# A change to a kernel

A Trainium2 kernel in Tile. Each change is traced through the code before it is run; then its result is given, and at the end why.

## The inputs

From the reference program:

~~~python
D_MODEL = 1024
BATCH = 1
SEQ = 256
DEPTH = 2
N_MIXERS = 2
N_A = (DEPTH + 1) // N_MIXERS
N_B = DEPTH // N_MIXERS
S5_WIDTH = D_MODEL
S5_GROUP = 16
S5_GROUPS = S5_WIDTH // S5_GROUP
S5_STATE = 64
S5_CHUNK = 128
S5_DT_MIN = 1e-3
S5_DT_MAX = 1e-1
N_HEADS = 8
HEAD_DIM = D_MODEL // N_HEADS
ATTN_WIDTH = N_HEADS * HEAD_DIM
MOBA_BLOCK = 256
MOBA_TOPK = 3
Q_BLOCK = 128
ROPE_THETA = 500000.0
ROT_DIM = HEAD_DIM // 4
D_FF = 2816
MACARON_WEIGHT = 0.5
EPS = 1e-6
GRID_W = 64
HEAD_DIM_2 = 64
ROPE_THETA_2 = 10000.0
NEG_INF = -1e30
A_HEADS = 8
A_KV_HEADS = 2
B_HEADS = 8
B_BRANCHES = ((128, 1), (512, 4), (2048, 16))
NUM_BUCKETS = 32
REL_MAX_DISTANCE = 1024
C_HEADS = 16
C_Q_RANK = 256
C_KV_RANK = 128
C_NOPE_DIM = 64
C_ROPE_DIM = 32
C_V_DIM = 64
D_FF_2 = 4 * D_MODEL
A_Q_W = A_HEADS * HEAD_DIM_2
A_KV_W = A_KV_HEADS * HEAD_DIM_2
B_W = B_HEADS * HEAD_DIM_2
AB_IN_W = A_Q_W + 2 * A_KV_W + 3 * B_W
AB_OUT_IN = A_Q_W + B_W
C_QK_DIM = C_NOPE_DIM + C_ROPE_DIM
def setup_inputs(seed=0):
    out = dict(first_inputs(seed))
    for name, value in second_inputs(seed + 1).items():
        if name != "x":
            out[name + "_2"] = value
    return out
def setup_inputs(seed=0):
    import zlib
    import numpy as np
    out = dict(_drawn_inputs(seed))
    spreads = {}
    factors = {'ffn_norm': 3.06,
     'mix_norm': 4.856,
     's5_a_re': 8.0,
     'moba_q_norm': 8.0,
     'moba_k_norm': 8.0,
     'norm_mix_g_2': 7.587,
     'norm_mlp_g_2': 2.716,
     'a_q_norm_g_2': 8.0,
     'a_k_norm_g_2': 8.0,
     'rel_bias_2': 3.854,
     'c_q_norm_g_2': 8.0,
     'c_kv_norm_g_2': 8.0,
     'final_norm_g_2': 2.713}
    for name, (base, spread) in spreads.items():
        noise = np.random.default_rng([zlib.crc32(name.encode()), seed]).standard_normal(out[name].shape)
        drawn = base * np.exp(spread * noise) if base else spread * noise
        out[name] = __import__('jax').numpy.asarray(drawn.astype(out[name].dtype))
    for name, factor in factors.items():
        out[name] = (out[name] * factor).astype(out[name].dtype)
    return out
~~~

## The kernel

This version passes the check below. Parts that the changes do not touch are left out, as marked.

~~~python
import heapq
from bisect import insort
from contextlib import contextmanager
import numpy as np
import concourse.bass as bass
import concourse.bacc as bacc
import concourse.tile as tile
from concourse import mybir
from concourse.masks import make_identity
F32 = mybir.dt.float32
F32R = mybir.dt.float32r
I32 = mybir.dt.int32
AF = mybir.ActivationFunctionType
ALU = mybir.AluOpType
AX = mybir.AxisListType
PSUM = bass.MemoryType.PSUM
MUL, ADD, SUB = ALU.mult, ALU.add, ALU.subtract
P = 128
T = 256
DM = 1024
KD = DM // P
FF = 2816 // P
FF2 = 4096 // P
EPS = 1e-6
# ... lines 25 to 31 stand in the diff
NORMS = ["ffn0", "ffn1", "ffn2", "ffn3", "s5", "moba", "ab", "mla", "mlp0", "mlp1", "final"]
HEAD, CRIT, FILL, LATE, BACK = range(5)
class VTile:
    def __init__(self, slot, make, shape, dt, bank=False, rank=None):
        self.slot, self.make, self.bank, self.rank = slot, make, bank, rank
        self.shape, self.dt = tuple(shape), dt
        self.free = int(np.prod(shape[1:]))
        self.grain = 1 if self.free <= 512 else 16
        self.acc = []
        self.users = 0
        self.real = None
        self.const = False
class View:
# ... lines 45 to 51 left out
    def rearrange(self, pat, **k):
        return self._on("rearrange", pat, **k)
    def unsqueeze(self, i):
        return self._on("unsqueeze", i)
    def to_broadcast(self, s):
        return self._on("to_broadcast", s)
    def bitcast(self, d):
        return self._on("bitcast", d)
    def raw(self, fn):
        return View(self.t, self.ap, self.path + ((fn, (), {}),))
# ... lines 62 to 66 left out
    def region(self):
        t, ap = self.t, list(self.ap.ap)
        off = self.ap.offset
        p0, f0 = divmod(off, t.free)
# ... lines 71 to 75 left out
        mask = 0
        for i in np.unique(idx // t.grain):
            mask |= 1 << int(i)
        return p0, p1, mask
# ... lines 80 to 92 left out
    def __init__(self, after=(), space=None, dram=False):
        self.after, self.space, self.dram = after, space, dram
# ... lines 95 to 155 left out
    def pool(self, name, after=(), **k):
# ... lines 157 to 252 left out
        left = {}
# ... lines 254 to 452 left out
class Net:
    def __init__(self, A, phases):
        self.A, self.phases = A, phases
# ... lines 456 to 467 left out
    def sb(self, tag, shape, dt=F32, bufs=1, pool=None):
        return self.r.tile(pool or self.pn, tag, shape, dt, bufs)
    def ps(self, bank):
        return self.r.tile("ps", "ps", [P, 512], bank=bank)
# ... lines 472 to 479 left out
        self.xs = [self.xc[:, :, i, :] for i in range(2)]
# ... lines 481 to 483 left out
        self.r_bc = c("r_bc", [P, T])
        self.rh_bc = c("rh_bc", [P, T])
        self.ident = c("ident", [P, P])
# ... lines 487 to 493 left out
        ps = self.ps(7)
# ... lines 495 to 505 left out
    def W(self, name, i):
        w = (name, i)
        if w not in self.w:
# ... lines 509 to 512 left out
            raw = r.tile("raw", "raw", [P, PIECE], rank=("raw", w))
# ... lines 514 to 538 left out
    def mm(self, cls, *w):
        for x in w:
            self.W(*x)
        n = len(self.r.ops)
        with self.r.group(cls):
            yield
        if w:
            self.r.ops[n].w = list(w)
    def wblk(self, w, b, n=P):
        return tuple(x[:, b * P:b * P + n] for x in self.W(*w))
    def mm3(self, out, w, x, start, stop):
        mm = self.E["P"].matmul
        mm(out, lhsT=w[0], rhs=x[0], start=start, stop=False, skip_group_check=True)
        mm(out, lhsT=w[0], rhs=x[1], start=False, stop=False, skip_group_check=True)
        mm(out, lhsT=w[1], rhs=x[0], start=False, stop=stop, skip_group_check=True)
    def mm2(self, out, w, x, start, stop):
        mm = self.E["P"].matmul
        x = x.rearrange("p g t -> p (g t)")
        both = lambda: mm(out, lhsT=w[0], rhs=x, start=start, stop=stop, skip_group_check=True)
        if not stop:
            both()
        mm(out[:, 0:T], lhsT=w[1], rhs=x[:, 0:T], start=False, stop=False, skip_group_check=True)
        if stop:
            both()
    def tok_mm(self, ps, x, k, t, w, o, n, start, stop):
        mm = self.E["P"].matmul
        xh, xl = (v[:, k, t * P:(t + 1) * P] for v in x)
        wh, wl = (v[:, o:o + n] for v in w)
        mm(ps, lhsT=xh, rhs=wh, start=start, stop=False, skip_group_check=True)
        mm(ps, lhsT=xh, rhs=wl, start=False, stop=False, skip_group_check=True)
        mm(ps, lhsT=xl, rhs=wh, start=False, stop=stop, skip_group_check=True)
    def xk(self, k):
        return [x[:, k, :] for x in self.xs]
    def split(self, hi, lo, src, scale=None):
        S, V = self.E["S"], self.E["V"]
        if scale is None:
            S.activation(hi, src, AF.Copy)
            V.tensor_tensor(lo, src, hi.bitcast(F32), op=SUB)
        else:
            S.activation(hi, src, AF.Copy, scale=scale)
            V.scalar_tensor_tensor(lo, src, scale, hi.bitcast(F32), op0=MUL, op1=SUB)
    def post_h(self, m, nxt):
        if nxt is None:
            return
        S, V, G = (self.E[e] for e in "SVG")
        h = self.h[:, m, :]
        g = self.gains[:, NORMS.index(nxt), m:m + 1]
        self.nsq = self.nsq % KD + 1
        if nxt != "final":
            self.split(self.xs[0][:, m, :], self.xs[1][:, m, :], h, g)
        if self.nsq == 1:
            G.tensor_tensor(self.sq, h, h, op=MUL)
        else:
            s = self.sb("sqk", [P, T], bufs=2, pool="wk")
            if nxt == "final" and self.nsq == KD:
                V.tensor_tensor(s, h, h, op=MUL)
                self.sq_last = s
            else:
                G.tensor_tensor(s, h, h, op=MUL)
# ... lines 598 to 604 stand in the diff
            for t in range(2):
                PE.matmul(ps[:, t:t + 1], lhsT=self.sq[:, t * P:(t + 1) * P], rhs=self.ones, start=True, stop=not final)
                if final:
                    PE.matmul(ps[:, t:t + 1], lhsT=self.sq_last[:, t * P:(t + 1) * P], rhs=self.ones, start=False, stop=True)
        ms = self.sb("ms", [P, 2], bufs=2, pool="wk")
        V.tensor_scalar(ms, ps[:, 0:2], 1.0 / DM, EPS, op0=MUL, op1=ADD)
        G.tensor_tensor(self.r_col, ms, self.mhalf[:, 0:2], op=ALU.pow)
        if bcast:
            ps = self.ps(bank)
            with self.r.group(CRIT):
# ... lines 615 to 620 stand in the diff
            S.activation(self.rh_bc, ps[:, 0:T], AF.Copy, scale=0.5)
    def table(self, func, after):
        with self.r.at(HEAD):
            self.E["S"].activation(self.sb("tab", [P, 1], pool="wk"), after[:, 0:1], func)
    def lead_mm(self, ph, outs):
        ko = self.korder
        n = len(outs)
        for k in ko:
            if ph == self.phases[0]:
                self.W(ph, k * n // 8)
                self.post_h(k, ph)
            for i in range(0, n, 2):
                w = (ph, (k * n + i) // 8)
                with self.mm(FILL, w):
                    for j in (i, i + 1):
                        outs[j](self.wblk(w, (k * n + j) % 8), k)
    def join(self, out, a, b):
        self.E["S"].activation(out, b, AF.Copy)
        self.E["V"].tensor_tensor(out, a, out, op=ADD)
    def blocks(self, n, wide):
        ko = self.korder
        ps, fns = [], []
        for i in range(n):
            if wide or i % 2 == 0:
                t = self.ps(self.bank % self.nmid)
                self.bank += 1
# ... lines 647 to 649 left out
            else:
                o = t[:, (i % 2) * T:(i % 2 + 1) * T]
                ps.append((o, None))
                fns.append(lambda w, k, o=o, f=i % 2 == 0: self.mm3(o, w, self.xk(k), k == ko[0] and f, k == ko[-1]))
        return ps, fns
    def ffn(self, ph, nxt):
        self.phase_pool(ph)
        ko = self.korder
        self.bank, self.nmid = 0, 6
# ... lines 659 to 664 left out
        self.make_r(6)
        for m in range(2):
            self.ev_gate(m, lead[2 * m:2 * m + 2], hid)
        for m in range(2, FF):
            ps, fns = self.blocks(2, wide)
            for q in range(4):
                w = (ph, 2 * m + ko[2 * q] // 4)
                with self.mm(FILL, w):
                    for k in ko[2 * q:2 * q + 2]:
                        for g in range(2):
                            fns[g](self.wblk(w, (2 * k + g) % 8), k)
# ... lines 676 to 679 left out
    def ev_gate(self, m, ps, hid):
        S, V = self.E["S"], self.E["V"]
# ... lines 682 to 693 left out
        V.tensor_tensor(hv, gr, u, op=MUL)
# ... lines 695 to 697 left out
        V = self.E["V"]
        self.phase_pool(ph)
        ko = self.korder
        self.bank, self.nmid = 0, 6
# ... lines 702 to 706 left out
        V.tensor_tensor(r2, self.r_bc, self.r_bc, op=MUL)
# ... lines 708 to 718 left out
    def ev_relu(self, m, ps, hid):
        S = self.E["S"]
# ... lines 721 to 724 left out
        self.split(hid[:, m, 0, :], hid[:, m, 1, :], z)
    def down(self, ph, w0, nk, hid, scale, nxt):
        V = self.E["V"]
        b = 0
        for m in range(KD):
            ps = self.ps(6 + m % 2)
            wide = nxt != "final" or m < KD - 1
            k = 0
            while k < nk:
                n = min(4 - b % 4, nk - k)
                w = (ph, w0 + b // 8)
                with self.mm(FILL, w):
                    for j in range(n):
                        blk, x = self.wblk(w, b % 8 + j), hid[:, k + j]
                        if wide:
                            self.mm2(ps, blk, x, k + j == 0, k + j == nk - 1)
                        else:
                            self.mm3(ps[:, 0:T], blk, (x[:, 0], x[:, 1]), k + j == 0, k + j == nk - 1)
# ... lines 743 to 745 left out
            if wide:
                self.join(t, ps[:, 0:T], ps[:, T:2 * T])
                V.tensor_tensor(t, t, scale, op=MUL)
            else:
                V.tensor_tensor(t, ps[:, 0:T], scale, op=MUL)
            V.tensor_tensor(self.h[:, m, :], self.h[:, m, :], t, op=ADD)
            self.post_h(m, nxt)
    def final(self, ph, nxt):
        V, G, D = (self.E[e] for e in "VGD")
        pb = self.make_r(6, final=True)
        for k in range(0, KD, 2):
            h = self.h[:, k:k + 2]
            if k < 6:
                for i in range(2):
                    V.tensor_tensor(h[:, i], h[:, i], pb, op=MUL)
            else:
                G.tensor_tensor(h, h, self.r_bc.unsqueeze(1).to_broadcast([P, 2, T]), op=MUL)
            D.dma_start(out=self.A["out"][:, k:k + 2], in_=h)
    def s5_prep(self):
        V, G, S, PE, D = (self.E[e] for e in "VGSPD")
        A = self.A
        NJ, NN = 32, 16
        self.r.pool("s5k")
        self.r.pool("s5t")
        keep = lambda tag, shape, dt=F32: self.sb(tag, shape, dt, pool="s5k")
# ... lines 771 to 777 stand in the diff
        D.dma_start(out=par, in_=A["s5_par"])
        D.dma_start(out=pb, in_=A["s5_b"])
        D.dma_start(out=pc, in_=A["s5_c"])
        D.dma_start(out=self.s5_dn, in_=A["s5_d"])
        small = lambda n, k=1: tmp(n, [P, k, NJ])
        tt = lambda e, o, a, b, op: e.tensor_tensor(o, a, b, op=op)
        stt = lambda o, a, s, b, op0, op1: V.scalar_tensor_tensor(o, a, s, b, op0=op0, op1=op1)
        def ts(o, a, s1, op0, s2=None, op1=None):
            if op1 is None:
                V.tensor_scalar(o, a, s1, None, op0=op0)
            else:
# ... lines 789 to 791 left out
        def rnd(o, a, s):
            ts(o, a, s, MUL, MAGIC, ADD)
            ts(o, o, MAGIC, SUB)
        def exp(o, x):
# ... lines 796 to 805 left out
            e = tmp("e", [P, NJ], I32)
            ts(e, n, 127.0, ADD, 8388608.0, MUL)
            tt(V, o, o, e.bitcast(F32), MUL)
# ... lines 809 to 813 left out
        tt(V, th, a_re, dt, MUL)
        exp(mag, th)
        tt(V, th, a_im, dt, MUL)
        n, r, s2 = t1, t2, t3
        e1 = small("e1", 2)
        cs, sn = e1[:, 0], e1[:, 1]
# ... lines 820 to 823 left out
        tt(V, s2, r, r, MUL)
# ... lines 825 to 831 left out
        ts(sn, s2, -1.0 / fact[15], MUL)
        for i in range(13, 1, -2):
            stt(sn, sn, (-1.0) ** (i // 2) / fact[i], s2, ADD, MUL)
        stt(sn, sn, 1.0, r, ADD, MUL)
        sg = th
        rnd(sg, n, 0.5)
        stt(sg, n, 0.5, sg, MUL, SUB)
        tt(V, sg, sg, sg, MUL)
        ts(sg, sg, -8.0, MUL, 1.0, ADD)
        bc2 = lambda x: x.unsqueeze(1).to_broadcast([P, 2, NJ])
        tt(V, e1, e1, bc2(sg), MUL)
        def cmul(o, x, y, u, v):
            tt(V, u, x, bc2(y[:, 0]), MUL)
            tt(V, v, x, bc2(y[:, 1]), MUL)
            tt(V, o[:, 0], u[:, 0], v[:, 1], SUB)
            tt(V, o[:, 1], u[:, 1], v[:, 0], ADD)
# ... lines 848 to 851 left out
        tt(V, lam[1], e1, bc2(mag), MUL)
        tt(V, m2, mag, mag, MUL)
        tt(V, self.s5_m4, m2, m2, MUL)
        cmul(e4[0], e1, e1, u, v)
        cmul(e4[1], e4[0], e4[0], u, v)
        tt(V, lam[2], e4[0], bc2(m2), MUL)
        cmul(lam[3], lam[2], lam[1], u, v)
        tt(V, lam[4], e4[1], bc2(self.s5_m4), MUL)
        num, coef = small("num", 2), small("coef", 2)
        rden = t1
        tt(V, t1, a_re, a_re, MUL)
        tt(V, t2, a_im, a_im, MUL)
        tt(V, t1, t1, t2, ADD)
# ... lines 865 to 867 left out
        tt(V, u, num, bc2(a_re), MUL)
        tt(V, v, num, bc2(a_im), MUL)
        tt(V, coef[:, 0], u[:, 0], v[:, 1], ADD)
        tt(V, coef[:, 1], u[:, 1], v[:, 0], SUB)
        tt(V, coef, coef, bc2(rden), MUL)
        tb = tmp("tb", [P, 2, 16, 64])
        tA = tmp("tA", [P, 1024])
        tB = tmp("tB", [P, 1024])
        pwg = tmp("pwg", [P, 2, NJ, 4])
        bb = tmp("bb", [P, 2, NJ, NN])
        ncr = tmp("ncr", [P, NJ, NN])
        nat = lambda x: x.rearrange("p (r j n) -> p r j n", r=2, j=NJ)
        ax, bx = nat(tA), nat(tB)
        shp = [P, 2, NJ, NN]
        bc = lambda x, i: x[:, i].unsqueeze(1).unsqueeze(3).to_broadcast(shp)
        tt(V, ax, pb, bc(coef, 0), MUL)
        tt(V, bx, pb, bc(coef, 1), MUL)
# ... lines 885 to 891 stand in the diff
            S.activation(lc[:, i].rearrange("p m r j -> p r m j"), w.rearrange("p r (m j) -> p r m j", j=4), AF.Copy)
# ... lines 893 to 899 stand in the diff
        D.dma_start(out=ld, in_=lt)
        G.memset(pwg[:, 0, :, 0], 1.0)
        G.memset(pwg[:, 1, :, 0], 0.0)
        for i in range(1, 4):
            S.activation(pwg[:, :, :, i], lam[i], AF.Copy)
        for i in range(1, 6):
# ... lines 906 to 924 stand in the diff
            G.memset(tb[:, 0, :, 0:1], 1.0)
            G.memset(tb[:, 1, :, 0:1], 0.0)
            w = 1
            while w < 64:
                ew = e4[w.bit_length()]
                nj = min(16, 512 // w)
                for j in range(0, 16, nj):
                    sh = [P, 2, nj, w]
                    a4 = tA[:, 0:2 * nj * w].rearrange("p (r j c) -> p r j c", r=2, j=nj)
                    b4 = tB[:, 0:2 * nj * w].rearrange("p (r j c) -> p r j c", r=2, j=nj)
                    src = tb[:, :, j:j + nj, 0:w]
                    ph = lambda i: ew[:, i, j0 + j:j0 + j + nj].unsqueeze(1).unsqueeze(3).to_broadcast(sh)
                    tt(V, a4, src, ph(0), MUL)
                    tt(V, b4, src, ph(1), MUL)
                    tt(V, tb[:, 0, j:j + nj, w:2 * w], a4[:, 0], b4[:, 1], SUB)
# ... lines 940 to 970 stand in the diff
            xb = lambda x: x[:, js, :].unsqueeze(2).to_broadcast(sh)
            pb_ = lambda i: pw[:, i, js, :].unsqueeze(3).to_broadcast(sh)
            out4 = [tmp(f"pg{n}", [P, T]) for n in range(4)]
            out4 = [x.rearrange("p (j s n) -> p j s n", j=4, s=4) for x in out4]
            prod = lambda n, x, i: (out4[n], xb(x), pb_(i))
            c = [prod(0, x0, 0), prod(1, x1, 1), prod(2, x2, 1), prod(3, x1, 0)]
            for o, i0, i1 in c:
                tt(G, o, i0, i1, MUL)
            for g in range(2):
                ps = slice(64 * g, 64 * g + 64)
                ov = lambda ri: out[ps, ri].rearrange("p j (s g n) -> p j s g n", s=4, g=2)[:, :, :, g, :]
                tt(G, ov(0), c[0][0][ps], c[1][0][ps], SUB)
                tt(G, ov(1), c[2][0][ps], c[3][0][ps], SUB)
        def tile_mats(m):
            enter(m)
            powers(pc[:, 0], pc[:, 1], ncr, pwg, gz, m)
            for g in range(2):
                ps = slice(64 * g, 64 * g + 64)
                S.activation(bz[ps, :, :, g * NN:(g + 1) * NN], bb[ps, :, 4 * m:4 * m + 4, :], AF.Copy)
            D.dma_start(out=self.s5_dr[m][:, 1024:2048], in_=gz.rearrange("p r j q -> p (r j q)"))
            p = self.ps(5)
            with self.r.group(CRIT):
                for ri in range(2):
                    for j in range(4):
# ... lines 995 to 1006 stand in the diff
                inputs(m + 2)
            tile_mats(m)
    def s5(self, ph, nxt):
        V, G, S, PE, D = (self.E[e] for e in "VGSPD")
        self.phase_pool("s5w")
        self.last.append("s5k")
        NZ = 2
        zss = [self.sb(f"zs{i}", [P, 2, 4, 64]) for i in range(NZ)]
        m4s = [self.sb(f"m4s{i}", [P, 4, 64]) for i in range(2)]
# ... lines 1016 to 1137 stand in the diff
                for i in range(4):
# ... lines 1139 to 1145 stand in the diff
                        for k in range(4 * q, 4 * q + 4):
# ... lines 1147 to 1153 stand in the diff
        if k == 0:
            self.acc = [self.ps(b) for b in (6, 7)]
        w = (name, k)
        with self.mm(LATE, w):
            for m in range(4):
                self.mm3(self.acc[m // 2][:, (m % 2) * T:(m % 2 + 1) * T], self.wblk(w, m), [x[:, k, :] for x in oT],
                         k == 0 and m % 2 == 0, k == KD - 1)
        if k == KD - 1:
            for m in range(4):
                self.add_h(m, self.acc[m // 2][:, (m % 2) * T:(m % 2 + 1) * T], nxt)
    def proj_tail(self, name, oT, nxt, banks):
        for p in range(2):
            ps = self.ps(banks[p])
            for k in range(KD):
                w = (name + "2", 2 * p + k // 4)
                with self.mm(LATE, w):
                    for g in range(2):
                        self.mm3(ps[:, g * T:(g + 1) * T], self.wblk(w, (k % 4) * 2 + g), [x[:, k, :] for x in oT],
# ... lines 1172 to 1176 left out
            self.E["V"].tensor_tensor(self.h[:, m, :], self.h[:, m, :], ps, op=ADD)
            self.post_h(m, nxt)
    def gemm(self, name, p, nk, width, lhs, out):
        per = min(PIECE // width, nk)
        for k in range(nk):
            w = (name, p * (nk // per) + k // per)
            with self.mm(FILL, w):
# ... lines 1184 to 1186 left out
    def moba(self, ph, nxt):
        V, G, S, PE, D = (self.E[e] for e in "VGSPD")
        A = self.A
# ... lines 1190 to 1192 left out
        mask = self.sb("mask", [P, P])
        for t, n in ((gain, "mb_gain"), (rope, "mb_rope"), (mask, "mb_mask")):
            D.dma_start(out=t, in_=A[n])
        oT = [self.sb(f"oT{i}", [P, KD, T], F32R) for i in range(2)]
        qs, vs = {}, {}
        def qkv(p):
            ps = [self.ps(6 * (p % 2) + t) for t in range(2)]
            self.gemm("moba_q", p, KD, 384, self.xs, lambda t: (ps[t][:, 0:384], True))
            if p == 0:
                self.make_r(6, bcast=False)
# ... lines 1203 to 1287 left out
    def softmax(self, ps, tab=None):
        V, S = self.E["V"], self.E["S"]
# ... lines 1290 to 1297 left out
        V.tensor_reduce(nm, src, AX.X, ALU.max, negate=True)
# ... lines 1299 to 1311 left out
            self.E["V"].tensor_copy(pT, ps)
# ... lines 1313 to 1322 left out
    def pv(self, ps, v, pT):
# ... lines 1324 to 1328 left out
    def bias_table(self, dst):
        D = self.E["D"]
        A = self.A
        rb = self.sb("rb", [32, 8])
        oh = self.sb("oh", [32, 512])
        lc = self.sb("lc", [8, 512])
        D.dma_start(out=rb, in_=A["ab_rel"])
        D.dma_start(out=oh, in_=A["ab_hot"])
        D.dma_start(out=lc, in_=A["ab_lnc"])
        ps = self.ps(2)
        with self.r.group(CRIT):
            self.E["P"].matmul(ps[0:8, :], lhsT=rb, rhs=oh, start=True, stop=True)
        row = self.sb("row", [8, 512])
        self.E["V"].tensor_tensor(row, ps[0:8, :], lc, op=ADD)
        dr = self.sb("ab_dr", [P, 8, 512], pool="dram")
        D.dma_start(out=dr.rearrange("q h i -> h q i"), in_=row.unsqueeze(1).to_broadcast([8, P, 512]))
        D.dma_start(out=dst, in_=dr.raw(lambda x: bass.AP(tensor=x.tensor, offset=x.offset + 127, ap=[[8 * 512 - 1, P], [512, 8], [1, 384]])))
    def ab(self, ph, nxt):
        V, G, S, PE, D = (self.E[e] for e in "VGSPD")
        A = self.A
# ... lines 1349 to 1351 left out
        D.dma_start(out=gain, in_=A["ab_gain"])
        D.dma_start(out=rope, in_=A["ab_rope"])
# ... lines 1354 to 1357 left out
        tab = self.sb("tab", [P, 8, 384])
# ... lines 1359 to 1364 left out
        def chunk(c):
            bank = (0, 6, 7)[nb[0] % 3]
# ... lines 1367 to 1471 left out
    def mla(self, ph, nxt):
        V, G, S, PE, D = (self.E[e] for e in "VGSPD")
        A = self.A
# ... lines 1475 to 1477 left out
        D.dma_start(out=rope, in_=A["ml_rope"])
        D.dma_start(out=gain, in_=A["ml_gain"])
# ... lines 1480 to 1486 left out
        def rope32(e, x, n, tag):
            sh = [P, 2, n, 32]
# ... lines 1489 to 1512 left out
        def down():
            pk, pr = self.ps(0)[:, 0:T], self.ps(1)[0:32, 0:T]
# ... lines 1515 to 1541 left out
        def heads4(c):
# ... lines 1543 to 1545 left out
            for t in range(2):
# ... lines 1547 to 1551 left out
                pv = ps.rearrange("p (h d) -> p h d", d=P)[:, :, 64:P]
# ... lines 1553 to 1622 left out
def blocks_of(w):
    k, f = w.shape
    return w.reshape(k // P, P, f // P, P).transpose(0, 2, 1, 3)
def slabs_of(b, per=8):
    n = b.shape[0]
    return np.ascontiguousarray(b.reshape(n // per, per, P, P).transpose(0, 2, 1, 3)).reshape(n // per, P, per * P)
def lay_gate_up(wg, wu):
    g, u = blocks_of(wg), blocks_of(wu)
    gu = np.stack([g, u], axis=2)
    head = gu[:, 0:2].reshape(-1, P, P)
    rest = gu[:, 2:].transpose(1, 0, 2, 3, 4).reshape(-1, P, P)
    return slabs_of(np.concatenate([head, rest]))
def lay_m_outer(w, lead=1):
    b = blocks_of(w)
    head = b[:, 0:lead].reshape(-1, P, P)
    rest = b[:, lead:].transpose(1, 0, 2, 3).reshape(-1, P, P)
    return slabs_of(np.concatenate([head, rest]))
def chunk_pieces(w, width):
    kt = w.shape[0] // P
    per = min(PIECE // width, kt)
    return np.ascontiguousarray(w.reshape(kt // per, per, P, width).transpose(0, 2, 1, 3)).reshape(kt // per, P, per * width)
def lay_proj(w):
    b = blocks_of(w)
    t = np.concatenate([b[:, 4:6].reshape(-1, P, P), b[:, 6:8].reshape(-1, P, P)])
    return slabs_of(np.ascontiguousarray(b[:, 0:4]).reshape(-1, P, P), 4), slabs_of(t)
def rel_tables():
# ... lines 1649 to 1657 left out
    return hot, np.ascontiguousarray(np.broadcast_to(lnc, (8, 512)))
def rope_tables(ang):
# ... lines 1660 to 1663 left out
    return np.ascontiguousarray(t.reshape(2, 2, P, -1).transpose(2, 0, 1, 3))
def inv_freq(theta, dim):
    return np.float32(theta) ** (-np.arange(0, dim, 2, dtype=np.float32) / np.float32(dim))
def feat(a):
    return np.ascontiguousarray(a.reshape(T, KD, P).transpose(2, 1, 0))
def lay_out(inp, phases):
    X = {}
    X["x"] = feat(inp["x"])
    rows = [inp["ffn_norm"][0, 0], inp["ffn_norm"][0, 1], inp["ffn_norm"][1, 0], inp["ffn_norm"][1, 1],
            inp["mix_norm"][0], inp["mix_norm"][1], inp["norm_mix_g_2"][0], inp["norm_mix_g_2"][1],
            inp["norm_mlp_g_2"][0], inp["norm_mlp_g_2"][1], inp["final_norm_g_2"]]
    X["gains"] = np.ascontiguousarray(np.stack(rows).reshape(len(rows), KD, P).transpose(2, 0, 1))
    for ph in phases:
        if ph.startswith("ffn"):
            l, j = divmod(int(ph[3]), 2)
            X["w_" + ph] = np.concatenate([lay_gate_up(inp["ffn_w_gate"][l, j], inp["ffn_w_up"][l, j]),
# ... lines 1680 to 1693 stand in the diff
            X["s5_d"] = np.ascontiguousarray(inp["s5_d"][0].reshape(KD, P).T)
        elif ph == "moba":
            wq = inp["moba_w_qkv"][0].reshape(DM, 3, 8, P)
            X["w_moba_q"] = np.concatenate([chunk_pieces(np.ascontiguousarray(wq[:, :, p]).reshape(DM, 384), 384) for p in range(8)])
            X["w_moba_o"], X["w_moba_o2"] = lay_proj(inp["moba_w_out"][0])
            X["mb_gain"] = np.ascontiguousarray(np.broadcast_to(np.stack([inp["moba_q_norm"][0], inp["moba_k_norm"][0]]), (P, 2, P)))
            X["mb_rope"] = rope_tables(np.arange(T, dtype=np.float32)[:, None] * inv_freq(500000.0, 32))
            X["mb_mask"] = np.where(np.arange(P)[None, :] <= np.arange(P)[:, None], 0.0, -1e30).astype(np.float32)
        elif ph == "ab":
            w = inp["ab_w_in_2"][0]
            wq = w[:, 0:512].reshape(DM, 2, 4, 64).transpose(0, 2, 1, 3).reshape(DM, 4, P)
            wb = w[:, 768:].reshape(DM, 3, 4, P)
            qk = lambda j: wb[:, 0:2, j].reshape(DM, 256)
            vv = lambda j: wb[:, 2, j:j + 2].reshape(DM, 256)
            ch = [w[:, 512:768], wq[:, 0:2].reshape(DM, 256), wq[:, 2:4].reshape(DM, 256),
                  qk(0), vv(0), qk(1), qk(2), vv(2), qk(3)]
            X["w_ab_in"] = np.concatenate([chunk_pieces(np.ascontiguousarray(c), 256) for c in ch])
            wo = inp["ab_w_out_2"][0]
            wa = wo[0:512].reshape(2, 4, 64, DM).transpose(1, 0, 2, 3).reshape(512, DM)
            X["w_ab_o"], X["w_ab_o2"] = lay_proj(np.concatenate([wa, wo[512:]]))
            g = np.stack([inp["a_q_norm_g_2"][0], inp["a_k_norm_g_2"][0]])
            g = np.stack([g, np.concatenate([g[:, 32:], g[:, :32]], axis=1)], axis=1)
            X["ab_gain"] = np.ascontiguousarray(np.broadcast_to(g, (P, 2, 2, 64)))
# ... lines 1717 to 1720 left out
            X["ab_rel"] = inp["rel_bias_2"]
            X["ab_hot"], X["ab_lnc"] = rel_tables()
        elif ph == "mla":
            wd = inp["c_w_down_2"][0]
            X["w_ml_down"] = slabs_of(blocks_of(np.ascontiguousarray(wd[:, :384])).transpose(1, 0, 2, 3).reshape(-1, P, P))
            X["w_ml_kr"] = np.ascontiguousarray(wd[:, 384:].reshape(KD, P, 32).transpose(1, 0, 2)).reshape(1, P, KD * 32)
            X["w_ml_uq"] = np.concatenate([chunk_pieces(np.ascontiguousarray(inp["c_w_uq_2"][0][:, 384 * c:384 * c + 384]), 384) for c in range(4)])
            X["w_ml_ukv"] = np.concatenate([chunk_pieces(np.ascontiguousarray(inp["c_w_ukv_2"][0][:, 512 * c:512 * c + 512]), 512) for c in range(4)])
            X["w_ml_o"], X["w_ml_o2"] = lay_proj(inp["c_w_out_2"][0])
            X["ml_gain"] = np.ascontiguousarray(np.concatenate([inp["c_q_norm_g_2"][0], inp["c_kv_norm_g_2"][0]]).reshape(3, P).T)
            X["ml_rope"] = rope_tables(np.arange(T, dtype=np.float32)[:, None] * inv_freq(10000.0, 32))
        elif ph.startswith("mlp"):
            l = int(ph[3])
            X["w_" + ph] = np.concatenate([lay_m_outer(inp["mlp_w1_2"][l], 4), lay_m_outer(inp["mlp_w2_2"][l])])
    return X
def program(X, phases):
    nc = bacc.Bacc("TRN2", target_bir_lowering=False, num_devices=1)
    A = {n: nc.dram_tensor(n, a.shape, mybir.dt.from_np(a.dtype), kind="ExternalInput").ap() for n, a in X.items()}
    A["out"] = nc.dram_tensor("out", (P, KD, T), F32, kind="ExternalOutput").ap()
    net = Net(A, phases)
# ... lines 1741 to 1745 left out
def kernel(**inputs):
    from concourse.bass_utils import run_bass_kernel_spmd as _run
    X = lay_out(inputs, PHASES)
# ... lines 1749 to 1752 left out
~~~

## The check

Each version is built for the chip and then run in the instruction-level simulator with its race detector on. The run must end, and the outputs must be finite and agree with the reference within bounds. A version can fail by a data race, a semaphore race, a deadlock, NaN or inf, wrong values, a read of memory that it has not written, or a refusal by the build. The simulator fills memory that was never written with NaN and refuses most reads of bytes that still belong to an earlier tile. Tile gives a tile its slot at its first write; tiles of one tag take their slots in the order in which the code first writes them, while other ready work may be reordered; a deadlock over slots is found when the kernel is built.

## Change 1, to the kernel above

~~~diff
--- before.py
+++ after.py
@@ -25,7 +25,7 @@
 PIECE = 1024
 NRAW, NHI, NLO = 6, 6, 5
 WARM = 10
-DIRECT = (0, 2)
+MT = 2688
 NOW = 1
 AHEAD = {"moba": 1, "ab": 1, "mla": 1}
 PHASES = ["ffn0", "s5", "ffn1", "ffn2", "moba", "ffn3", "ab", "mlp0", "mla", "mlp1", "final"]
@@ -598,7 +598,7 @@
                 G.tensor_tensor(self.sq, self.sq, s, op=ADD)
         if nxt == "final":
             S.activation(h, h, AF.Copy, scale=g)
-    def make_r(self, bank, bcast=True, final=False):
+    def make_r(self, bank, bcast=True, final=False, steps=False):
         S, V, G, PE = (self.E[e] for e in "SVGP")
         ps = self.ps(bank)
         with self.r.group(CRIT):
@@ -615,6 +615,9 @@
                 for t in range(2):
                     PE.matmul(ps[:, t * P:(t + 1) * P], lhsT=self.r_col[:, t:t + 1].to_broadcast([P, P]),
                               rhs=self.ident, start=True, stop=True)
+            if steps:
+                S.activation(self.r_bc.rearrange("p (s c) -> p s c", s=4), ps[:, 0:T].rearrange("p (c s) -> p s c", s=4), AF.Copy)
+                return None
             S.activation(self.r_bc, ps[:, 0:T], AF.Copy)
             if final:
                 return ps[:, 0:T]
@@ -771,7 +774,7 @@
         tmp = lambda tag, shape, dt=F32: self.sb(tag, shape, dt, pool="s5t")
         self.s5_m4 = keep("s5_m4", [P, NJ])
         self.s5_dn = keep("s5_dn", [P, KD])
-        self.s5_dr = [self.sb(f"s5_dr{m}", [P, 3072], pool="dram") for m in range(KD)]
+        self.s5_dr = [self.sb(f"s5_dr{m}", [P, MT], pool="dram") for m in range(KD)]
         par = tmp("par", [P, 3, NJ])
         pb = tmp("pb", [P, 2, NJ, NN])
         pc = tmp("pc", [P, 2, NJ, NN])
@@ -885,7 +888,7 @@
         tt(V, bb[:, 0], ax[:, 0], bx[:, 1], SUB)
         tt(V, bb[:, 1], ax[:, 1], bx[:, 0], ADD)
         S.activation(ncr, pc[:, 0], AF.Copy, scale=-1.0)
-        lc = tA[:, 0:T].rearrange("p (s m r j) -> p s m r j", s=4, m=KD, r=2)
+        lc = tA[:, 0:T].rearrange("p (m s r j) -> p s m r j", s=4, m=KD, r=2)
         for i in range(4):
             w = small("lw", 2)
             cmul(w, lam[4 - i], coef, u, v)
@@ -893,7 +896,7 @@
         p = self.ps(5)
         with self.r.group(CRIT):
             for i in range(2):
-                PE.transpose(p[:, i * P:(i + 1) * P], lc[:, 2 * i:2 * i + 2].rearrange("p s m r j -> p (s m r j)"), self.ident)
+                PE.transpose(p[:, i * P:(i + 1) * P], tA[:, i * P:(i + 1) * P], self.ident)
         lt = tB[:, 0:2 * P]
         S.activation(lt, p[:, 0:2 * P], AF.Copy)
         ld = self.sb("s5_l", [P, 2 * P], pool="dram")
@@ -906,19 +909,17 @@
             cmul(e4[i + 1], e4[i], e4[i], u, v)
         mask = tmp("mask", [P, 2])
         D.dma_start(out=mask, in_=A["s5_mask"])
-        two = lambda x: x.rearrange("p (m r j c) -> p m r j c", m=2, r=2, j=4)
-        tf = tb.rearrange("p r j c -> p (r j c)")
-        bts = [two(tf[:, 1024 * i:1024 * i + 1024]) for i in range(2)]
-        lbs = [two(pb.rearrange("p r j n -> p (r j n)")), tmp("lb", [P, 2, 2, 4, 64])]
+        bt = tb.rearrange("p r j c -> p (r j c)")[:, 0:1024].rearrange("p (m r c) -> p m r c", m=KD, r=2)
+        lbs = [pb.rearrange("p r j n -> p (r j n)").rearrange("p (m s r c) -> p m s r c", m=2, s=4, r=2), tmp("lb", [P, 2, 4, 2, 64])]
         gz = tmp("gz", [P, 2, 4, P])
-        et = tmp("et", [P, 2, 4, P])
-        tz = tmp("tz", [P, 4, P])
+        et = tmp("et", [P, 4, 2, P])
+        lags = [tmp(f"lag{i}", [P, P]) for i in range(2)]
         bz = tmp("bz", [P, 2, 4, 32])
         i4 = tmp("i4", [P, 32])
         for q in range(4):
             c = slice(32 * q, 32 * q + 32)
             S.activation(i4[c], self.ident[c, c], AF.Copy)
-        for z in (gz, tz, bz):
+        for z in (gz, bz):
             G.memset(z, 0.0)
         def table(half):
             j0 = 16 * half
@@ -940,31 +941,30 @@
                     tt(V, tb[:, 1, j:j + nj, w:2 * w], a4[:, 1], b4[:, 0], ADD)
                 w *= 2
             for m in range(4):
-                D.dma_start(out=self.s5_dr[4 * half + m][:, 2560:3072].rearrange("p (r j c) -> p r j c", r=2, j=4),
+                D.dma_start(out=self.s5_dr[4 * half + m][:, 2176:MT].rearrange("p (r j c) -> p r j c", r=2, j=4),
                             in_=tb[:, :, 4 * m:4 * m + 4, :])
         def inputs(m):
-            for s in range(4):
-                D.dma_start(out=bts[m // 2 % 2][32 * s:32 * s + 32], in_=A["s5_bt"][:, m:m + 2])
             lb = lbs[m // 2 % 2]
-            for s in range(4):
+            for j in range(4):
                 for g in range(2):
-                    a = 32 * s + 16 * g
-                    off = (64 * (s % 2) + 8 * m) * 2 * P + (s // 2) * P + 64 * g
-                    row = lambda y, off=off: bass.AP(tensor=y.tensor, offset=y.offset + off, ap=[[0, 16], [2 * P, 16], [1, 64]])
-                    D.dma_start(out=lb[a:a + 16].rearrange("p m r j c -> p (m r j) c"), in_=ld.raw(row))
+                    a = 32 * j + 16 * g
+                    off = (m % 4 * 32 + j) * 2 * P + (m // 4) * P + 64 * g
+                    row = lambda y, off=off: bass.AP(tensor=y.tensor, offset=y.offset + off, ap=[[0, 16], [8 * P, 16], [1, 64]])
+                    D.dma_start(out=lb[a:a + 16].rearrange("p m s r c -> p (m s r) c"), in_=ld.raw(row))
         def enter(m):
-            sh = [P, 2, T]
-            flat = lambda x: x.rearrange("p r j c -> p r (j c)")
-            x, l = flat(bts[m // 2 % 2][:, m % 2]), flat(lbs[m // 2 % 2][:, m % 2])
-            a, b = (z[:, 0:2 * T].rearrange("p (r c) -> p r c", r=2) for z in (tA, tB))
-            tt(V, a, x, l[:, 0].unsqueeze(1).to_broadcast(sh), MUL)
-            tt(G, b, x, l[:, 1].unsqueeze(1).to_broadcast(sh), MUL)
-            ec = tA[:, 2 * T:4 * T].rearrange("p (r c) -> p r c", r=2)
+            sh = [P, 2, 4, 64]
+            x, l = bt[:, m], lbs[m // 2 % 2][:, m % 2]
+            a, b = (z[:, 0:4 * P].rearrange("p (r s c) -> p r s c", r=2, s=4) for z in (tA, tB))
+            by = lambda i: l[:, :, i].unsqueeze(1).to_broadcast(sh)
+            tt(V, a, x.unsqueeze(2).to_broadcast(sh), by(0), MUL)
+            tt(G, b, x.unsqueeze(2).to_broadcast(sh), by(1), MUL)
+            ec = tA[:, 4 * P:8 * P].rearrange("p (r s c) -> p r s c", r=2, s=4)
             tt(V, ec[:, 0], a[:, 0], b[:, 1], SUB)
             tt(V, ec[:, 1], a[:, 1], b[:, 0], ADD)
             for g in range(2):
-                S.activation(et[:, :, :, 64 * g:64 * g + 64], ec.rearrange("p r (j c) -> p r j c", j=4), AF.Copy, scale=mask[:, g:g + 1])
-            D.dma_start(out=self.s5_dr[m][:, 0:1024], in_=et.rearrange("p r j q -> p (r j q)"))
+                for r in range(2):
+                    S.activation(et[:, :, r, 64 * g:64 * g + 64], ec[:, r], AF.Copy, scale=mask[:, g:g + 1])
+            D.dma_start(out=self.s5_dr[m][:, 0:1024], in_=et.rearrange("p s r q -> p (s r q)"))
         def powers(x0, x1, x2, pw, out, m):
             sh = [P, 4, 4, NN]
             js = slice(4 * m, 4 * m + 4)
@@ -995,12 +995,11 @@
                         PE.matmul(p[32 * j:32 * j + 32, 0:P], lhsT=bz[:, ri, j, :], rhs=gz[:, ri, j, :], start=(ri == 0), stop=(ri == 1),
                                   skip_group_check=True)
             V.scalar_tensor_tensor(p[:, 0:32], i4, self.s5_dn[:, m:m + 1], p[:, 0:32], op0=MUL, op1=ADD)
-            for s in range(4):
-                for j in range(4):
-                    S.activation(tz[32 * s:32 * s + 32, j, 32 * s:P], p[32 * j:32 * j + 32, 0:P - 32 * s], AF.Copy)
-            D.dma_start(out=self.s5_dr[m][:, 2048:2560], in_=tz.rearrange("p j q -> p (j q)"))
+            S.activation(lags[m % 2], p[:, 0:P], AF.Copy)
+            D.dma_start(out=self.s5_dr[m][:, 2048:2176], in_=lags[m % 2])
         for half in range(2):
             table(half)
+        D.dma_start(out=bt, in_=A["s5_bt"])
         inputs(0)
         for m in range(KD):
             if m % 2 == 0 and m + 2 < KD:
@@ -1016,122 +1015,128 @@
         for t in zss + m4s:
             G.memset(t, 0.0)
         gt = self.sb("gt", [P, KD, T])
-        us, mts, acc = {}, {}, []
-        banks = (6, 7, 3, 5)
+        us, mts, pu = {}, {}, {}
+        sbanks = (1, 2, 3, 5)
+        steps = lambda x: x.rearrange("p (c s) -> p s c", s=4)
         def load(m):
-            mts[m] = self.sb("mt", [P, 3072], bufs=4)
+            mts[m] = self.sb("mt", [P, MT], bufs=4)
             D.dma_start(out=mts[m], in_=self.s5_dr[m])
-        def shuf(m, ps):
-            u2 = us[m] = self.sb("u2", [P, 4, 64], bufs=8)
-            step = lambda x: x.rearrange("p (c s) -> p s c", s=4)
-            blk = [(32 * j, 32 * s, j, s) for j in range(4) for s in range(4)]
-            if m in DIRECT:
-                pv, rv = step(ps[:, 0:T]), step(self.r_bc)
-                for a, b, j, s in blk:
-                    V.tensor_tensor(u2[b:b + 32, j, :], pv[a:a + 32, s, :], rv[a:a + 32, s, :], op=MUL)
-            else:
-                u = self.sb("u", [P, T], bufs=3)
-                V.tensor_tensor(u, ps[:, 0:T], self.r_bc, op=MUL)
-                for a, b, j, s in blk:
-                    S.activation(u2[b:b + 32, j, :], step(u)[a:a + 32, s, :], AF.Copy)
+        def scale(m):
+            u = us[m] = self.sb("u", [P, 4, 64], bufs=8)
+            V.tensor_tensor(u, steps(pu[m // 2][:, m % 2 * T:(m % 2 + 1) * T]), self.r_bc.rearrange("p (s c) -> p s c", s=4), op=MUL)
         def state(m):
-            u2, mt = us[m], mts[m]
-            et = mt[:, 0:1024].rearrange("p (r j q) -> p r j q", r=2, j=4)
-            ps = self.ps(2).rearrange("p (r j c) -> p r j c", r=2, j=4)
+            u, mt = us[m], mts[m]
+            et = mt[:, 0:1024].rearrange("p (s r q) -> p s r q", s=4, r=2)
+            ps = [self.ps(b)[:, 0:P].rearrange("p (r c) -> p r c", r=2) for b in sbanks]
             with self.r.group(CRIT):
                 for ri in range(2):
-                    for j in range(4):
-                        PE.matmul(ps[:, ri, j, :], lhsT=et[:, ri, j, :], rhs=u2[:, j, :], start=True, stop=True)
+                    for s in range(4):
+                        for j in range(4):
+                            a = slice(32 * j, 32 * j + 32)
+                            PE.matmul(ps[j][:, ri, :], lhsT=et[a, s, ri, :], rhs=u[a, s, :], start=s == 0, stop=s == 3,
+                                      skip_group_check=True)
             m4 = m4s[m % 2]
             S.activation(m4[:, :, 1:64], self.s5_m4[:, 4 * m:4 * m + 4].unsqueeze(2).to_broadcast([P, 4, 63]), AF.Copy)
-            ct = mt[:, 2560:2816].unsqueeze(1).to_broadcast([P, 2, T])
-            sn = mt[:, 2816:3072].unsqueeze(1).to_broadcast([P, 2, T])
-            pr = ps.rearrange("p r j c -> p r (j c)")
-            t = lambda n: self.sb(n, [P, 2, T], bufs=2)
-            a, b, v = t("sa"), t("sb"), t("sv")
-            V.tensor_tensor(a, pr, ct, op=MUL)
-            V.tensor_tensor(b, pr, sn, op=MUL)
-            G.tensor_tensor(v[:, 0], a[:, 0], b[:, 1], op=ADD)
-            G.tensor_tensor(v[:, 1], a[:, 1], b[:, 0], op=SUB)
+            tab = mt[:, 2176:MT].rearrange("p (e j c) -> p e j c", e=2, j=4)
+            sh = [P, 2, 2, 64]
+            ab = self.sb("sa", [P, 2, 2, T], bufs=2)
+            for j in range(4):
+                V.tensor_tensor(ab[:, :, :, 64 * j:64 * j + 64], ps[j].unsqueeze(1).to_broadcast(sh),
+                                tab[:, :, j].unsqueeze(2).to_broadcast(sh), op=MUL)
+            v = self.sb("sv", [P, 2, T], bufs=2)
+            G.tensor_tensor(v[:, 0], ab[:, 0, 0], ab[:, 1, 1], op=ADD)
+            G.tensor_tensor(v[:, 1], ab[:, 0, 1], ab[:, 1, 0], op=SUB)
             m4 = m4.rearrange("p j c -> p (j c)")
-            w = t("sw")
+            w = self.sb("sw", [P, 2, T], bufs=2)
             for ri in range(2):
                 V.tensor_tensor_scan(w[:, ri], m4, v[:, ri], 0.0, op0=MUL, op1=ADD)
-            a2, b2 = t("sa"), t("sb")
-            V.tensor_tensor(a2, w, ct, op=MUL)
-            V.tensor_tensor(b2, w, sn, op=MUL)
+            ab = self.sb("sa", [P, 2, 2, T], bufs=2)
+            V.tensor_tensor(ab, w.unsqueeze(1).to_broadcast([P, 2, 2, T]),
+                            mt[:, 2176:MT].rearrange("p (e q) -> p e q", e=2).unsqueeze(2).to_broadcast([P, 2, 2, T]), op=MUL)
             z = zss[m % NZ]
-            a2, b2 = (x.rearrange("p r (j c) -> p r j c", j=4) for x in (a2, b2))
-            G.tensor_tensor(z[:, 0, :, 1:64], a2[:, 0, :, 0:63], b2[:, 1, :, 0:63], op=SUB)
-            G.tensor_tensor(z[:, 1, :, 1:64], a2[:, 1, :, 0:63], b2[:, 0, :, 0:63], op=ADD)
+            ab = ab.rearrange("p e r (j c) -> p e r j c", j=4)
+            G.tensor_tensor(z[:, 0, :, 1:64], ab[:, 0, 0, :, 0:63], ab[:, 1, 1, :, 0:63], op=SUB)
+            G.tensor_tensor(z[:, 1, :, 1:64], ab[:, 0, 1, :, 0:63], ab[:, 1, 0, :, 0:63], op=ADD)
         def outy(m):
-            z, u2, mt = zss[m % NZ], us[m], mts[m]
+            z, u, mt = zss[m % NZ], us[m], mts[m]
             gz = mt[:, 1024:2048].rearrange("p (r j q) -> p r j q", r=2, j=4)
-            tz = mt[:, 2048:2560].rearrange("p (j q) -> p j q", j=4)
-            ps = self.ps(4).rearrange("p (h j c) -> p h j c", h=2, j=4)[:, 0]
+            ps = self.ps(4)[:, 0:T].rearrange("p (s c) -> p s c", s=4)
             with self.r.group(CRIT):
-                for j in range(4):
-                    PE.matmul(ps[:, j, :], lhsT=tz[:, j, :], rhs=u2[:, j, :], start=True, stop=False)
-                    PE.matmul(ps[:, j, :], lhsT=gz[:, 0, j, :], rhs=z[:, 0, j, :], start=False, stop=False)
-                    PE.matmul(ps[:, j, :], lhsT=gz[:, 1, j, :], rhs=z[:, 1, j, :], start=False, stop=True)
-            gv = gt[:, m, :].rearrange("p (c s) -> p s c", s=4)
-            for j in range(4):
+                for d in range(4):
+                    for j in range(4):
+                        a = slice(32 * j, 32 * j + 32)
+                        PE.matmul(ps[a, d:4, :], lhsT=mt[a, 2048 + 32 * d:2080 + 32 * d], rhs=u[a, 0:4 - d, :], start=d == 0, stop=False,
+                                  skip_group_check=True)
                 for s in range(4):
-                    S.activation(gv[32 * j:32 * j + 32, s, :], ps[32 * s:32 * s + 32, j, :], AF.Gelu_apprx_tanh)
-            sp = [self.sb(f"gs{i}", [P, T], F32R, bufs=3) for i in range(2)]
+                    for ri in range(2):
+                        for j in range(4):
+                            a = slice(32 * j, 32 * j + 32)
+                            PE.matmul(ps[a, s, :], lhsT=gz[:, ri, j, 32 * s:32 * s + 32], rhs=z[:, ri, j, :], start=False,
+                                      stop=s == 3 and ri == 1, skip_group_check=True)
+            S.activation(gt[:, m, :].rearrange("p (s c) -> p s c", s=4), ps, AF.Gelu_apprx_tanh)
+            sp = gss[m] = [self.sb(f"gs{i}", [P, T], F32R, bufs=KD) for i in range(2)]
             if m == KD - 1:
                 self.table(AF.Sigmoid, gt[:, m, :])
             self.split(sp[0], sp[1], gt[:, m, :])
-            return sp
-        def umm(m, ps):
+        def umm(m):
+            if m % 2 == 0:
+                pu[m // 2] = self.ps(4 if m == 2 else 0)
+            ps = pu[m // 2][:, m % 2 * T:(m % 2 + 1) * T]
             w = ("s5i", m)
             for q in range(2):
                 with self.mm(FILL, w):
                     for k in range(4 * q, 4 * q + 4):
-                        self.mm3(ps[:, 0:T], self.wblk(w, k), self.xk(k), k == 0, k == KD - 1)
-        def glu(k, sp):
-            if k == 0:
-                acc.extend(self.ps(b) for b in banks)
-            w = ("s5g", k)
-            step = 4 if k < KD - 1 else 1
-            for q in range(KD // step):
-                with self.mm(FILL, w):
-                    for m in range(step * q, step * q + step):
-                        self.mm3(acc[m // 2][:, (m % 2) * T:(m % 2 + 1) * T], self.wblk(w, m), sp, k == 0 and m % 2 == 0, k == KD - 1)
+                        self.mm3(ps, self.wblk(w, k), self.xk(k), k == 0 and m % 2 == 0, k == KD - 1)
+            scale(m)
+        def half(m):
+            return acc[m // 2][:, (m % 2) * T:(m % 2 + 1) * T]
+        def glu(k):
+            w = ("s5g", k // 2)
+            with self.mm(FILL, w):
+                for m in range(4):
+                    self.mm3(half(m), self.wblk(w, k % 2 * 4 + m), gss[k], k == 0 and m % 2 == 0, k == KD - 1)
+        def gate(k, ps):
+            s = self.sb("sg", [P, T], bufs=2)
+            S.activation(s, ps, AF.Sigmoid)
+            V.tensor_tensor(gt[:, k, :], gt[:, k, :], s, op=MUL)
+            self.split(self.xs[0][:, k, :], self.xs[1][:, k, :], gt[:, k, :])
+            return s
+        gss = {}
         load(0)
         load(1)
-        pu = [self.ps(i) for i in range(2)]
+        pu[0] = self.ps(0)
         for k in range(KD):
             w = ("s5i", k // 4)
             with self.mm(FILL, w):
                 for i in range(2):
-                    self.mm3(pu[i][:, 0:T], self.wblk(w, (k % 4) * 2 + i), self.xk(k), k == 0, k == KD - 1)
-        self.make_r(6)
-        shuf(0, pu[0])
-        shuf(1, pu[1])
-        for m in range(2, 4):
-            ps = self.ps((3, 5)[m - 2])
-            umm(m, ps)
-            shuf(m, ps)
+                    self.mm3(pu[0][:, i * T:(i + 1) * T], self.wblk(w, (k % 4) * 2 + i), self.xk(k), k == 0 and i == 0, k == KD - 1)
+        self.make_r(6, steps=True)
+        scale(0)
+        scale(1)
+        umm(2)
+        umm(3)
+        acc = [self.ps(b) for b in (6, 7)]
         for m in range(KD):
-            if m + 4 < KD:
-                ps = self.ps(m % 2)
-                umm(m + 4, ps)
-                shuf(m + 4, ps)
+            if m < 4:
+                umm(m + 4)
             state(m)
-            sp = outy(m)
+            outy(m)
             if m + 2 < KD:
                 load(m + 2)
-            glu(m, sp)
-        xh, xl = self.xs
-        for k in range(KD):
-            s = self.sb("sg", [P, T], bufs=2)
-            S.activation(s, acc[k // 2][:, (k % 2) * T:(k % 2 + 1) * T], AF.Sigmoid)
-            V.tensor_tensor(gt[:, k, :], gt[:, k, :], s, op=MUL)
-            self.split(xh[:, k, :], xl[:, k, :], gt[:, k, :])
+            glu(m)
+        for k in range(4):
+            gate(k, half(k))
+        for k in range(4, KD):
+            ps = self.ps(sbanks[k - 4])[:, 0:T]
+            w = ("s5g", k)
+            for q in range(2):
+                with self.mm(FILL, w):
+                    for i in range(4 * q, 4 * q + 4):
+                        self.mm3(ps, self.wblk(w, i), gss[i], i == 0, i == KD - 1)
+            s = gate(k, ps)
         if nxt and nxt[:3] == "ffn":
             self.table(AF.Silu, s)
-        ys = [self.ps(t) for t in (0, 1, 2, 4)]
+        ys = [self.ps(t) for t in (0, 4, 6, 7)]
         for k in range(KD):
             w = ("s5o", k // 2)
             with self.mm(FILL, w):
@@ -1139,7 +1144,7 @@
                     self.mm3(ys[i][:, 0:T], self.wblk(w, (k % 2) * 4 + i), self.xk(k), k == 0, k == KD - 1)
         for m in range(KD):
             if m >= 4:
-                y = self.ps(banks[m - 4])[:, 0:T]
+                y = self.ps(sbanks[m - 4])[:, 0:T]
                 w = ("s5o", m)
                 for q in range(2):
                     with self.mm(FILL, w):
@@ -1147,7 +1152,7 @@
                             self.mm3(y, self.wblk(w, k), self.xk(k), k == 0, k == KD - 1)
             else:
                 y = ys[m][:, 0:T]
-            V.tensor_tensor(self.h[:, m, :], self.h[:, m, :], y, op=ADD)
+            V.tensor_tensor(steps(self.h[:, m, :]), steps(self.h[:, m, :]), y.rearrange("p (s c) -> p s c", s=4), op=ADD)
         for m in range(KD):
             self.post_h(m, nxt)
     def proj(self, k, name, oT, nxt):
@@ -1680,14 +1685,14 @@
                                            lay_m_outer(inp["ffn_w_down"][l, j])])
         elif ph == "s5":
             X["w_s5i"] = lay_m_outer(inp["s5_w_in"][0], 2)
-            X["w_s5g"] = slabs_of(blocks_of(inp["s5_w_glu"][0]).reshape(-1, P, P))
+            X["w_s5g"] = lay_m_outer(inp["s5_w_glu"][0], 4)
             X["w_s5o"] = lay_m_outer(inp["s5_w_out"][0], 4)
             ldt = np.broadcast_to(inp["s5_log_dt"][0][:, None], (64, 64))
             par = np.stack([inp["s5_a_re"][0], inp["s5_a_im"][0], ldt])
             X["s5_par"] = np.ascontiguousarray(par.reshape(3, 32, 2, 64).transpose(2, 3, 0, 1)).reshape(P, 3, 32)
             b = np.stack([inp["s5_b_re"][0], inp["s5_b_im"][0]])
             X["s5_b"] = np.ascontiguousarray(b.reshape(2, 32, 2, 64, 16).transpose(2, 3, 0, 1, 4)).reshape(P, 2, 32, 16)
-            X["s5_bt"] = np.ascontiguousarray(b.reshape(2, KD, 4, 2, 64, 16).transpose(3, 5, 1, 0, 2, 4)).reshape(32, KD, 2, 4, 64)
+            X["s5_bt"] = np.ascontiguousarray(b.reshape(2, KD, 4, 2, 64, 16).transpose(2, 3, 5, 1, 0, 4)).reshape(P, KD, 2, 64)
             X["s5_mask"] = np.stack([(np.arange(P) // 16 % 2 == g).astype(np.float32) for g in range(2)], axis=1)
             c = np.stack([inp["s5_c_re"][0], inp["s5_c_im"][0]])
             X["s5_c"] = np.ascontiguousarray(c.reshape(2, 32, 2, 16, 64).transpose(2, 4, 0, 1, 3)).reshape(P, 2, 32, 16)
~~~

### Trace

1. The hunks, in order.
 - `DIRECT` goes; `MT = 2688` arrives.
 - `make_r` gains `steps`, writing `r_bc` step-major and returning early.
 - `s5_dr` narrows from 3072 to MT.
 - `lc` becomes (m s r j) over tA, transposed as flat halves of tA.
 - `bts`, `tz` and the s-split `et` give way to `bt` (in tb), `et` [P,4,2,P] and `lags`; the `gz`, `bz` memset stays.
 - The table goes to columns 2176:MT; `inputs` and `enter` are rewritten.
 - `lags` goes to 2048:2176; one load of `bt` follows the tables.
 - `s5`: `shuf` becomes `scale`; `state` uses banks 1, 2, 3, 5; `outy` uses bank 4; `umm` shares banks 0 and 4 in pairs; `glu` is split into two halves; `ys` uses banks 0, 4, 6, 7; h is added through a stepped view.
 - `s5g` and `s5_bt` get new host layouts.

2. Does the early return leave something unset? `rh_bc` is skipped and `r_bc` is permuted. Inside s5 only `scale` reads `r_bc`, as "p (s c)", which is the order written. `ffn` calls `make_r(6)` without `steps` before its evacuations. Closed.

3. `lc` and `ld`. For m=5, s=2, r=1, j=3 the flat column is 5·32+16+4+3 = 183, in half 1 at row 55. `inputs(4)` with j=3 has `off = (m % 4 * 32 + j) * 2 * P + (m // 4) * P + 64 * g`: row 3, half 1. Its middle step of 8P is four rows of 2P. For the second m, s=2, r=1 the index is t = 8+5 = 13, giving row 3+52 = 55. The destination order (m s r) agrees. Eight DMAs of 16 partitions fill all 128, so no byte of `lb` is left unwritten. `pb` holds 1024 elements = 2·4·2·64, so the `lbs[0]` view fits.

4. `bt`. The host transpose (2,3,5,1,0,4) gives (j,g,n,m,r,state) = [P,KD,2,64], 1024 per partition, matching `tb...[:, 0:1024]`. `table(1)` also uses tb and its DMAs read it; the load of `bt` comes later in program order on the same tile, so the tracked write-after-read dependence orders it. `bt` is the last use of tb.

5. `enter`. x [P,2,64] unsqueezed at 2 and l[:, :, i] unsqueezed at 1 both broadcast to [P,2,4,64]. a occupies tA[0:512], ec tA[512:1024]. `ec[:, 0]` is re·re − im·im and `ec[:, 1]` the cross sum. `et[:, :, r, 64g:64g+64]` is written for every r and g, so dropping its memset leaves nothing unwritten. The mask (p//16 % 2) matches partition 32j+16g+n. The DMA order "s r q" is how `state` reads it.

6. `lags`. p[32j+in, 32·lag+out] is written by the `bz`/`gz` matmuls for all four j, then its first 32 columns by the Vector add, then copied whole. Each piece has a writer. 1024+1024+128+512 = 2688 = MT, so every loaded column of `s5_dr` was stored.

7. `state`. For j=3 the operands are et[96:128, s, ri, :] and u[96:128, s, :]: K=32, M=128, N=64. The four row tiles run concurrently; do they share a bank? The Trainium skill's PSUM page reports a collision for different row tiles in one bank and quadrant. Here `self.ps(b) for b in sbanks` gives each j its own bank. `start=s == 0` for ri=1 clears bits over the finished ri=0 columns, not data, and nothing adds to ri=0 afterwards. Row start 96 is among the positions 0/32/64/96 the TensorE page allows.

8. Vector half of `state`. ab[:, e, r] = x_r·tab_e. v0 = ab00+ab11 and v1 = ab01−ab10 equal the old a0+b1 and a1−b0. The z formulas match likewise. Each multiply has one PSUM input; GpSimd touches SBUF only. Patterns have three free dimensions, as in `bc`.

9. `outy`. Trips d=0: rows 32j into ps[32j.., 0:4], N=256. d=1: u[a,0:3] into steps 1..3. d=3: u[a,0:1] into step 3. This is the old lower-triangular `tz`. Then gz at K=128 adds each state term. Does the start at j=1 erase the bits of j=0? The zero region is bank × written quadrant, and j writes quadrant j only; the retained `tile_mats` loop, interleaving j under `start=(ri == 0)`, depends on the same rule. Do row tiles collide? They write one bank, but row tile j reaches only quadrant j. The PSUM page measures TensorE collisions between row tiles in one bank and quadrant; AWS's quoted wording forbids different row tiles in one bank more broadly. The K=128 matmuls cover all the row groups, so no disjoint row tile meets them in a quadrant. The strict reading stays a residual risk. `stop` is set only at s=3, but `last_mm` has no observable effect on hardware, and these matmuls all pass `skip_group_check=True`.

10. Paired `umm`. m=2 starts bank 4 and writes columns 0:256; m=3 has `k == 0 and m % 2 == 0` false, finds its columns' bits clear and overwrites. `scale(2)` may overlap `umm(3)` in the bank: Tile serializes same-bank pairs of two engines. The lead loop does the same with i.

11. Bank lifetimes. Bank 0: pu[0] until `scale(1)`, then pu[2] (m=0,1), then pu[3] (m=2,3), then ys[0]. Bank 4: pu[1] ends at `scale(3)`, before `outy(0)`. Banks 6, 7: `make_r` (bank 6 only), then acc until gate(3), then ys. Banks 1, 2, 3, 5: state, then late glu, then y. No tile is used after its successor's first write in the code's order, so no cycle arises here.

12. `glu`. `lay_m_outer(w, 4)` puts block k·4+m at slab k//2, index k%2·4+m; output block m≥4 at slab m, index i. Both reads match. The late half needs all `gss`: bufs=KD=8 keeps them. `gate` overwrites `xs`, whose last reader is umm(7); the late glu reads `gss`. `us` has 8 buffers, `mt` 4 with load(m+2).

13. Space in s5w: gs +10,240 B, u −3,072 B, mt −6,144 B, others equal: +1,024 B. In s5t `tz` −2,048, `lags` +1,024. The growth is small and the total cannot be formed.

14. Token order. gt, gate and y stay step-major; the last add views h as `steps` and y as "p (s c)", so token 4c+s meets its value.

15. Weighing: layouts, bits, banks and first writes all close. The riskiest new access is the diagonal row tiles in bank 4, closed by `ps[a, d:4, :]`, one quadrant per row tile. The forecast is that it passes, with a bank conflict the likeliest failure.

Verdict before the run: it passes the check (chance of passing: 71 in 100).

### Result

The version passed the check.

## Why change 1 passed

A near version was refused by the build:

~~~text
ValueError: Not enough space for pool "ffn0" with 50 kb per partition, max_allocated=0 in MemoryType.SB. There was 43.875 kb per partition left
  Pool allocated at kernel.py:429
  line 1754, in kernel: nc = program(X, PHASES)
  line 1749, in program: emit(net, sched, nc, tc)
  line 452, in emit: closed(stack[-1])
  line 438, in closed: p.cm.__exit__(None, None, None)
~~~

From that version to this one:

~~~diff
--- before.py
+++ after.py
@@ -910,7 +910,6 @@
         mask = tmp("mask", [P, 2])
         D.dma_start(out=mask, in_=A["s5_mask"])
-        bt = tmp("bt", [P, KD, 2, 64])
-        D.dma_start(out=bt, in_=A["s5_bt"])
-        lbs = [tmp(f"lb{i}", [P, 2, 4, 2, 64]) for i in range(2)]
+        bt = tb.rearrange("p r j c -> p (r j c)")[:, 0:1024].rearrange("p (m r c) -> p m r c", m=KD, r=2)
+        lbs = [pb.rearrange("p r j n -> p (r j n)").rearrange("p (m s r c) -> p m s r c", m=2, s=4, r=2), tmp("lb", [P, 2, 4, 2, 64])]
         gz = tmp("gz", [P, 2, 4, P])
         et = tmp("et", [P, 4, 2, P])
@@ -1001,4 +1000,5 @@
         for half in range(2):
             table(half)
+        D.dma_start(out=bt, in_=A["s5_bt"])
         inputs(0)
         for m in range(KD):
~~~

The tightest place is SBUF space. The near version gave `bt` and both `lb{i}` their own s5t tiles: [P, KD, 2, 64] and [P, 2, 4, 2, 64] are each 1024 floats, 4 KiB a partition, 12 KiB together. Its message says pool "ffn0" wanted 50 kb with 43.875 kb left, 6.125 kb short. That s5t was open beside "ffn0" is likely; the message names only the latter.

Here `bt` is a view of `tb` and `lbs[0]` a view of `pb`, so one 4 KiB tile remains. The 8 KiB saved covers the shortfall, leaving 1.875 kb if nothing else differs. Against the earlier kernel, s5t loses `tz` (2 KiB) and gains two `lags` (1 KiB).

Reuse holds only if the old contents are dead. `D.dma_start(out=bt, in_=A["s5_bt"])` follows both `table(half)` calls, whose DMAs are the last readers of the tables in `tb`. The last printed reads of the original `pb` are `tt(V, ax, pb, ...)` and `tt(V, bx, pb, ...)`, before `inputs(0)`. Tile's tracked dependences order each overwrite after those reads.

The deciding rule, that open pools must fit together, comes from the message.

The trace in hindsight. Step 4 closed the `tb` reuse and step 13 the space change: `tz` −2,048 and `lags` +1,024, recounted as correct. Step 13 formed no total, and it did not name the 8 KiB saved by the views. Step 3 sized the `pb` view (1024 elements) without naming its last old reader.

Step 8 is false in "Each multiply has one PSUM input": the second `ab` multiply reads `w` and `mt`, both in SBUF, so it has none. Step 5 is false in "dropping its memset": `et` had no memset in the earlier kernel, whose loop was `for z in (gz, tz, bz):`, and only `tz` left that loop. Its finding that every part of `et` is written stands.

The pass settles the layouts, accumulation and build space for the checker. Step 9's doubt about row tiles sharing bank 4 stays open for the chip (not run): measured collisions are per bank and quadrant, while the quoted AWS wording is broader.

To carry over. When separate scratch tiles become views of older tiles to fit SBUF, count the bytes saved against the shortfall, and check that each first overwrite follows, in program order, the last read of the old contents.
